# A change to a kernel

A Trainium2 kernel in Tile. Each change is traced through the code before it is run; then its result is given, and at the end why.

## The inputs

From the reference program:

~~~python
D_MODEL = 1024
BATCH = 1
SEQ = 512
DEPTH = 2
GRID_W = 64
CTX_LEN = 256
EPS = 1e-6
ATT_HEADS = 6
ATT_KV_HEADS = 2
HEAD_DIM = 64
ATT_W = ATT_HEADS * HEAD_DIM
KV_W = ATT_KV_HEADS * HEAD_DIM
ROPE_AXIS_DIM = HEAD_DIM // 2
ROPE_THETA = 10000.0
Q_BLOCK = 128
SSD_HEADS = 6
SSD_HEAD_DIM = 64
SSD_W = SSD_HEADS * SSD_HEAD_DIM
SSD_GROUPS = 2
SSD_STATE = 64
SSD_CONV = 3
SSD_CHUNK = 128
SSD_CONV_CH = SSD_W + 2 * SSD_GROUPS * SSD_STATE
HY_W = 256
HY_ORDER = 2
HY_SHORT = 3
HY_BANDS = 16
HY_POS_DIM = 1 + 2 * HY_BANDS
HY_FILTER_HID = 64
HY_FAST_DECAY = 0.3
HY_SLOW_DECAY = 1.5
HY_TARGET = 1e-2
MIX_W = ATT_W + SSD_W + HY_W
D_IN = ATT_W + 2 * KV_W + SSD_W + SSD_CONV_CH + 2 * SSD_HEADS + (HY_ORDER + 1) * HY_W
N_EXPERTS = 16
N_GROUPS = 4
EXPERTS_PER_GROUP = N_EXPERTS // N_GROUPS
GROUP_SCORE_TOPK = 2
TOP_K = 2
D_FF = 256
kernel_name = 'hybrid_ssd_hyena_gqa_moe_prefix_dit'
~~~

The reference program's inputs, by name, type and shape:

~~~text
x: float32 [1, 512, 1024]
c: float32 [1, 1024]
ctx: float32 [1, 256, 1024]
c_ctx: float32 [1024]
w_mod: float32 [2, 1024, 6144]
b_mod: float32 [2, 6144]
g_mix: float32 [2, 1024]
g_ffn: float32 [2, 1024]
w_in: float32 [2, 1024, 2444]
q_norm: float32 [2, 64]
k_norm: float32 [2, 64]
ssd_conv_w: float32 [2, 3, 640]
ssd_conv_b: float32 [2, 640]
ssd_dt_bias: float32 [2, 2, 6]
ssd_a_log: float32 [2, 2, 6]
ssd_d: float32 [2, 6]
ssd_norm: float32 [2, 384]
hy_conv_w: float32 [2, 3, 768]
hy_conv_b: float32 [2, 768]
hy_w1: float32 [2, 33, 64]
hy_b1: float32 [2, 64]
hy_freq: float32 [2, 64]
hy_w2: float32 [2, 64, 64]
hy_b2: float32 [2, 64]
hy_w3: float32 [2, 64, 1024]
hy_bias: float32 [2, 2, 256]
w_out: float32 [2, 1024, 1024]
w_router: float32 [1024, 16]
router_bias: float32 [16]
w_gate: float32 [2, 16, 1024, 256]
w_up: float32 [2, 16, 1024, 256]
w_down: float32 [2, 16, 256, 1024]
g_final: float32 [1024]
~~~

## The kernel

This version passes the check below. Parts that the changes do not touch are left out, as marked.

~~~python
import math
from contextlib import ExitStack
import numpy as np
import concourse.bass as bass
import concourse.tile as tile
from concourse import mybir
F32 = mybir.dt.float32
F32R = mybir.dt.float32r
BF16 = mybir.dt.bfloat16
I32 = mybir.dt.int32
AF = mybir.ActivationFunctionType
OP = mybir.AluOpType
AX = mybir.AxisListType
P = 128
D = 1024
NLAT = 512
NCTX = 256
NT = NLAT + NCTX
TL = NLAT // P
TA = NT // P
DEPTH = 2
EPS = 1e-6
NE = 16
HD = 64
MAGIC = 12582912.0
COL_HY, COL_XBC, COL_Z, COL_Q, COL_KV, COL_DT = 1676, 1024, 640, 0, 384, 1664
WI_HY, WI_XBC, WI_Z = 0, 6 * 1024, 11 * 1024
WI_Q = 14 * 1024
WI_KV = WI_Q + 8 * 384
WI_N = WI_KV + 8 * 268
C_ID, C_TF, C_TB, C_TS, C_ONE = 0, 128, 256, 384, 512
C_COS, C_SIN = 640, 768
C_I16, C_R16 = 896, 912
C_G4, C_R4 = 928, 932
C_ETH = 936
C_GM = 952
C_OV = C_GM
C_IO = C_OV + 16
C_TK = C_IO + P
C_TI = C_TK + TA
C_G2 = C_TI + 36
C_N = C_G2 + 6
V_C = 0
V_L = 16
VL_GM, VL_GF, VL_BM, VL_XW, VL_XB, VL_HW, VL_HB, VL_SN, VL_SD = 0, 8, 16, 64, 79, 84, 102, 108, 111
VL_N = 114
R_Q, R_K, R_DTB, R_AL = 0, 64, 128, 140
RL_N = 152
R_RB = DEPTH * RL_N
R_N = R_RB + NE
RE, HE = 8, 12
PW = (0.7, 1.5)
RW = (0.5, 0.5)
FW = (1, 1, 2)
NS = 1
KD = (6, 2)
NPE = (6, 3)
def tile_kernel(tc, I, out, dbg=None):
    nc = tc.nc
    es = ExitStack()
    ACT, DVE, POOL, PE, SP = nc.scalar, nc.vector, nc.gpsimd, nc.tensor, nc.sync
    const = es.enter_context(tc.tile_pool(name="const", bufs=1))
    sm = es.enter_context(tc.tile_pool(name="sm", bufs=3))
    psum = es.enter_context(tc.tile_pool(name="psum", bufs=5, space=bass.MemoryType.PSUM))
    turn = [0]
    def bank(dt=F32, kind="a"):
        if kind is None:
            turn[0] += 1
            kind = "aababaab"[turn[0] % 8]
        return psum.tile([P, 512], dt, name="bank", tag=kind, bufs=5 if kind == "a" else 3)
    def dump(name, ap):
        if dbg is not None and name in dbg:
            SP.dma_start(dbg[name], ap)
    def f(ap):
        return ap.bitcast(F32)
    vec = const.tile([P, V_L + DEPTH * VL_N], F32, name="vec")
    SP.dma_start(vec, I["vec"])
    cst = const.tile([P, C_N], F32, name="cst")
    SP.dma_start(cst, I["cst"])
    row = const.tile([P, R_N], F32, name="row")
    wr = const.tile([P, 8, 32], F32, name="wr")
    ident = cst[:, C_ID:C_ID + P]
    identr = const.tile([P, P], F32R, name="identr")
    ACT.copy(identr, ident)
    trib = const.tile([P, 2, P], BF16, name="trib")
    DVE.tensor_copy(trib[:, 0], cst[:, C_TS:C_TS + P])
    DVE.tensor_copy(trib[:, 1], cst[:, C_ONE:C_ONE + P])
    eps = const.tile([P, 1], F32, name="eps")
# ... lines 89 to 95 left out
    kd[0, 1] = tc.dram_tile([2, 1, P, 1024], F32, name="kd0c")
    ar = [tc.dram_tile([TA * 12, P], F32, name=f"ar{l}") for l in range(DEPTH)]
    def lv(l, o, n=1):
        return vec[:, V_L + l * VL_N + o:V_L + l * VL_N + o + n]
    def split(pool, src, hi, lo, lo_eng=None):
        ACT.copy(hi, src)
        (lo_eng or DVE).tensor_sub(lo, src, f(hi))
    def split_in(pool, nm, n, src, raws, his, lo_eng=None):
        raw = pool.tile([P, n], F32, name=f"r{nm}", tag=f"r{nm}", bufs=raws)
        w = src.shape[-1]
        SP.dma_start(raw[:, 0:w], src)
        hi = pool.tile([P, n], F32R, name=f"h{nm}", tag=f"h{nm}", bufs=his)
        lo = pool.tile([P, n], F32R, name=f"l{nm}", tag=f"l{nm}", bufs=his)
        split(pool, raw[:, 0:w], hi[:, 0:w], lo[:, 0:w], lo_eng)
        return hi, lo
    def mm3(o, lh, ll, rh, rl, start, stop):
        PE.matmul(o, lh, rh, start=start, stop=False)
        PE.matmul(o, lh, rl, start=False, stop=False)
        PE.matmul(o, ll, rh, start=False, stop=stop)
    c32 = const.tile([P, 8, 32], F32, name="c32")
# ... lines 116 to 118 left out
    mcol = [const.tile([P, 48, 2], F32, name=f"mcol{l}") for l in range(DEPTH)]
    def adaln(l, c0, c1, wp, mb=6):
        for ch in range(c0, c1):
            ps = bank(kind="b")
            for h in range(4):
                raw = wp.tile([P, 2, 256], F32, name="mraw", tag="mraw", bufs=mb)
                SP.dma_start(raw, I["wm"][l, :, ch, h])
                for j in range(2):
                    k = 2 * (h % 2) + j
                    PE.matmul(ps[32 * k:32 * k + 32, 0:256], c32[:, 2 * h + j], raw[:, j], start=(h < 2),
                              stop=(h >= 2))
            ms = sm.tile([P, 256], F32, name="ms", bufs=1)
            DVE.tensor_copy(ms, ps[:, 0:256])
            pt = bank(kind="b")
            for j in range(2):
                PE.transpose(pt[:, P * j:P * j + P], ms[:, j * P:(j + 1) * P], ident)
            DVE.tensor_reduce(mcol[l][:, 2 * ch:2 * ch + 2, :],
                              pt[:, 0:256].rearrange("p (j k v) -> p j v k", j=2, k=4)[:, :, 0:2], axis=AX.X,
                              op=OP.add)
# ... lines 138 to 140 left out
    ab = [const.tile([P, 2, 2, 8], F32, name=f"ab{l}") for l in range(DEPTH)]
    def affine(l, which):
        g = lv(l, VL_GM if which == 0 else VL_GF, 8)
        s0 = 8 if which == 0 else 32
        for v in range(2):
            DVE.scalar_tensor_tensor(ab[l][:, which, v], mcol[l][:, s0:s0 + 8, v], 1.0, g, OP.add, OP.mult)
    def bcast(dst, col):
        for h in range(2):
            ps = bank(kind=None)
            for k in range(4):
                PE.transpose(ps[:, k * P:(k + 1) * P], col(4 * h + k).to_broadcast([P, P]), ident)
            (ACT.copy if h else DVE.tensor_copy)(dst[:, 512 * h:512 * h + 512], ps)
    def sine(dst, ps, n, rows, b, fr, pool):
        a = pool.tile([P, 512], F32, name="sina", tag="s512", bufs=6)
        k = pool.tile([P, 512], F32, name="sink", tag="s512", bufs=6)
        a, k = a[0:rows, 0:n], k[0:rows, 0:n]
        DVE.tensor_scalar(a, ps, b, fr, OP.add, OP.mult)
        DVE.tensor_scalar(k, a, 1.0 / (2 * math.pi), MAGIC, OP.mult, OP.add)
        DVE.tensor_scalar(k, k, -MAGIC, None, OP.add)
        DVE.scalar_tensor_tensor(a, k, -6.28125, a, OP.mult, OP.add)
        DVE.scalar_tensor_tensor(a, k, -(2 * math.pi - 6.28125), a, OP.mult, OP.add)
        DVE.tensor_scalar(a, a, 3.1415925, -3.1415925, OP.min, OP.max)
        ACT.activation(dst, a, AF.Sin)
    def load_dft(pool, c, apart=False):
        n = 2 if c == 0 else 1
        fh = pool.tile([P, n, 4, n * P], F32R, name=f"fh{c}", tag=f"fh{c if apart else 0}")
        fl = pool.tile([P, n, 4, n * P], F32R, name=f"fl{c}", tag=f"fl{c if apart else 0}")
        nm = "dftl" if c == 0 else "dftc"
        POOL.dma_start(fh.rearrange("p a b c -> p (a b c)"), I[nm][0])
        POOL.dma_start(fl.rearrange("p a b c -> p (a b c)"), I[nm][1])
        return fh, fl
    def load_inv(pool, c):
        n = 2 if c == 0 else 1
        gh = pool.tile([P, n, 2, n * P], F32R, name="gh", tag="gh")
        gl = pool.tile([P, n, 2, n * P], F32R, name="gl", tag="gl")
        nm = "invl" if c == 0 else "invc"
        POOL.dma_start(gh.rearrange("p a b c -> p (a b c)"), I[nm][0])
        POOL.dma_start(gl.rearrange("p a b c -> p (a b c)"), I[nm][1])
        return gh, gl
    def filters(pool):
        w1 = pool.tile([33, DEPTH, 64], F32, name="w1")
        w2 = pool.tile([64, DEPTH, P], F32, name="w2")
        hv = pool.tile([P, DEPTH, 3], F32, name="hv")
        ft = pool.tile([33, 768], F32, name="ft")
# ... lines 185 to 189 left out
        win = pool.tile([P, 6, 256], F32, name="win")
        dft = {}
        for l in range(DEPTH):
            cs = (0, 1) if l == 0 else (0,)
            bias = pool.tile([1, 512], F32, name="bias")
            SP.dma_start(bias, I["hy_bias"][l])
            w3 = pool.tile([P, 1024], F32, name="w3", tag="K", bufs=2)
# ... lines 197 to 200 left out
            for c in cs:
                L = 512 if c == 0 else 256
# ... lines 203 to 205 left out
                h1 = pool.tile([64, 512], F32, name="h1", tag="s512", bufs=6)
# ... lines 207 to 210 left out
                h2 = pool.tile([P, 512], F32, name="h2", tag="s512", bufs=6)
                sine(h2[:, 0:L], ps[:, 0:L], L, P, hv[:, l, 1:2], hv[:, l, 2:3], pool)
                hs[c] = pool.tile([P, 512], F32R, name=f"hs{c}")
# ... lines 214 to 216 left out
            wsd = pool.tile([P, 2, 512], F32, name="wsd", tag="K", bufs=2)
            POOL.tensor_add(wsd[:, 0], w3[:, 0:512], w3[:, 512:1024])
            POOL.tensor_sub(wsd[:, 1], w3[:, 0:512], w3[:, 512:1024])
            w3h = pool.tile([P, 2, 512], F32R, name="w3h")
            w3l = pool.tile([P, 2, 512], F32R, name="w3l")
            split(pool, wsd, w3h, w3l, POOL)
            yield
            for c in cs:
                n = 2 if c == 0 else 1
                L = n * 256
# ... lines 227 to 229 left out
                for o in range(2):
                    SDh = pool.tile([P, 4, 2, 256], F32R, name="SDh")
                    SDl = pool.tile([P, 4, 2, 256], F32R, name="SDl")
                    for i in range(2 * n):
# ... lines 234 to 239 left out
                        sd = pool.tile([P, 2, 256], F32, name="sd", tag="s512", bufs=6)
# ... lines 241 to 250 left out
                    for kt in range(n):
                        K = pool.tile([P, 4, 256], F32, name="K", tag="K", bufs=2)
                        for s in range(2):
# ... lines 254 to 261 left out
                            ot = pool.tile([P, 256], F32, name="ot", bufs=2)
# ... lines 263 to 270 left out
    def rstd_of(xt, scr):
        ss = sm.tile([P, 1], F32, name="ss")
        ACT.activation(scr, xt, AF.Square, accum_out=ss)
        rs = sm.tile([P, 1], F32, name="rs")
        ACT.activation(rs, ss, AF.Sqrt, bias=eps, scale=1.0 / D)
        DVE.reciprocal(rs, rs)
        return rs
    def to_features(l, v, xn, pool, hh, hl):
        n = len(xn) * P
        for k in range(8):
            ps = bank(kind=None)
            for t in range(len(xn)):
                PE.transpose(ps[:, t * P:(t + 1) * P], xn[t][:, k * P:(k + 1) * P], ident)
            hf = pool.tile([P, 512], F32, name="hf", bufs=2)
            DVE.tensor_scalar(hf[:, 0:n], ps[:, 0:n], ab[l][:, 0, v, k:k + 1], mcol[l][:, k, v:v + 1],
                              OP.mult, OP.add)
            s = slice(v * NLAT, v * NLAT + n)
            ACT.copy(hh[:, k, s], hf[:, 0:n])
            POOL.tensor_sub(hl[:, k, s], hf[:, 0:n], f(hh[:, k, s]))
    def norm1(pool, hh, hl):
        for v, t0, nt in ((0, 0, TL), (1, TL, TA - TL)):
            xn = []
            for t in range(nt):
                xt = pool.tile([P, D], F32, name="xt", bufs=2)
                SP.dma_start(xt, I["xin"][(t0 + t) * P:(t0 + t + 1) * P])
                xs = pool.tile([P, D], F32, name="xs", bufs=4)
# ... lines 297 to 301 left out
            yield
    def wload(wp, l, off, n, nm="w", raws=2, his=2):
        return split_in(wp, nm, 1072, I["wi"][l, :, off:off + n], raws, his)
    def proj_feat(wp, l, off, hh, hl, use, filler=None):
        wh, wl = wload(wp, l, off, 1024)
        for c, t0, n in ((0, 0, NLAT), (1, NLAT, NCTX)):
            if not use[c]:
                continue
            ps = bank(kind="b")
            for k in range(8):
                if filler and c == 0 and k in (0, 4):
                    filler(1)
                s = slice(k * P, (k + 1) * P)
                mm3(ps[:, 0:n], wh[:, s], wl[:, s], hh[:, k, t0:t0 + n], hl[:, k, t0:t0 + n], k == 0, k == 7)
            yield c, ps[:, 0:n], n
    def conv(dst, ps, n, w, b):
        ACT.activation(dst, ps, AF.Identity, bias=b, scale=w[:, 1:2])
        DVE.scalar_tensor_tensor(dst[:, 1:n], ps[:, 0:n - 1], w[:, 0:1], dst[:, 1:n], OP.mult, OP.add)
        DVE.scalar_tensor_tensor(dst[:, 0:n - 1], ps[:, 1:n], w[:, 2:3], dst[:, 0:n - 1], OP.mult, OP.add)
    def to_tokens(src, n, cb, par, ps):
        for jt in range(n):
            PE.transpose(ps[:, jt * P:(jt + 1) * P], src[:, par + jt * 256:par + jt * 256 + 255:2], ident)
    def hy_proj(l, wp, hh, hl, pool, u, filler):
        use = (True, l == 0)
        for c in range(2 if l == 0 else 1):
            n = 2 if c == 0 else 1
            u[c] = (pool.tile([P, 2, n, 256], F32R, name=f"zh{c}"), pool.tile([P, 2, n, 256], F32R, name=f"zl{c}"),
                    pool.tile([P, 2, n, 256], F32, name=f"x1{c}"), pool.tile([P, 2, n * 256], F32, name=f"x2{c}"))
        for b in range(6):
            cb = b % 2
            for c, ps, m in proj_feat(wp, l, WI_HY + b * 1024, hh, hl, use, filler):
# ... lines 333 to 340 left out
                d = wp.tile([P, 512], F32, name="ud", tag="ud", bufs=2)
# ... lines 342 to 356 left out
    def hy_conv(l, c, u, pool, mix, t0):
        n = 2 if c == 0 else 1
        W = n * 256
# ... lines 360 to 362 left out
        for o in range(2):
            yh = pool.tile([P, 2, 4, 256], F32R, name="yh", tag="yh")
            yl = pool.tile([P, 2, 4, 256], F32R, name="yl", tag="yl")
            for kt in range(n):
                K = pool.tile([P, 4, 256], F32, name="Kt", tag="Kt")
                SP.dma_start(K.rearrange("p a b -> p (a b)"), kd[l, c][o, kt])
                Z = pool.tile([P, 4, 256], F32, name="Z", tag="Z")
                for s in range(2):
# ... lines 371 to 377 left out
                    ot = pool.tile([P, 256], F32, name="zo", tag="zo", bufs=2)
# ... lines 379 to 384 left out
                t2 = pool.tile([P, 2, 256], F32, name="t2", tag="t2")
                t3 = pool.tile([P, 2, 256], F32, name="t3", tag="t3")
# ... lines 387 to 401 left out
            def inv_mat(par, kt, s):
                if par == 0:
                    return gh[:, kt, s], gl[:, kt, s]
                return fh[:, kt, 2 * s + 1], fl[:, kt, 2 * s + 1]
# ... lines 406 to 422 left out
            for par in range(2):
# ... lines 424 to 431 left out
                zz = pool.tile([P, 512], F32, name="zz", tag="zz", bufs=2)
# ... lines 433 to 440 left out
            if o == 1:
                for cb in range(2):
# ... lines 443 to 445 left out
                    DVE.tensor_mul(mix[:, cb, t0:t0 + 256].rearrange("p (j q) -> p q j", q=2),
                                   ps[:, 0:256].rearrange("p (q j) -> p q j", q=2),
                                   x2[:, cb].rearrange("p (j q) -> p q j", q=2))
    def ssd_proj(l, wp, hh, hl, xb, filler):
        for b in range(5):
            for c, ps, n in proj_feat(wp, l, WI_XBC + b * 1024, hh, hl, (True, l == 0 or b < 4), filler):
                s = slice(0, NLAT) if c == 0 else slice(NLAT, NT)
                conv(xb[:, b, s], ps, n, lv(l, VL_XW + 3 * b, 3), lv(l, VL_XB + b))
            yield
    def z_proj(l, wp, hh, hl, z, filler):
        for b in range(3):
            for c, ps, n in proj_feat(wp, l, WI_Z + b * 1024, hh, hl, (True, l == 0), filler):
                s = slice(0, NLAT) if c == 0 else slice(NLAT, NT)
                ACT.copy(z[:, b, s], ps)
            yield
    def ssd_coef(l, dtr, pool):
        n12 = [P, TA, 12]
        rl = l * RL_N
        x = pool.tile(n12, F32, name="dx")
        DVE.tensor_add(x, dtr, row[:, rl + R_DTB:rl + R_DTB + 12].unsqueeze(1).to_broadcast(n12))
        e = pool.tile(n12, F32, name="de")
        DVE.scalar_tensor_tensor(e, x, -1.0, x, OP.mult, OP.min)
        ACT.activation(e, e, AF.Exp)
        v = pool.tile(n12, F32, name="dv")
        DVE.tensor_scalar(v, e, 1.0, None, OP.add)
        d = pool.tile(n12, F32, name="dd")
        DVE.tensor_scalar(d, v, 1.0, None, OP.subtract)
        m = pool.tile(n12, F32, name="dm")
# ... lines 474 to 481 left out
        dt = pool.tile(n12, F32, name="dt")
        DVE.scalar_tensor_tensor(dt, x, 0.0, v, OP.max, OP.add)
        a = pool.tile([P, 12], F32, name="da")
        ACT.activation(a, row[:, rl + R_AL:rl + R_AL + 12], AF.Exp)
        dA = pool.tile(n12, F32, name="dA")
# ... lines 487 to 493 left out
        ac = pool.tile(n12, F32, name="ac")
        for g in range(2):
            ACT.copy(ac[:, :, 6 * g:6 * g + 6], av[:, g])
        tot = pool.tile(n12, F32, name="tot")
        ACT.copy(tot, tv)
        ea = pool.tile(n12, F32, name="ea")
        ACT.activation(ea, ac, AF.Exp)
        we = pool.tile(n12, F32, name="we")
# ... lines 502 to 504 left out
        dec = pool.tile(n12, F32, name="dec")
        ACT.activation(dec, tot, AF.Exp)
        ld = pool.tile(n12, F32, name="ld")
# ... lines 508 to 511 left out
    def ssd_states(l, xb, dtr, pool):
# ... lines 513 to 518 left out
        at = pool.tile([72, P], F32, name="act")
        ACT.copy(at, ps[0:72, 0:P])
        SP.dma_start(ar[l], at)
        xt = pool.tile([P, TA, 384], F32, name="xtok")
        ct = pool.tile([P, TA, P], F32, name="ctok")
        full = list(range(TL)) + ([4, 5] if l == 0 else [])
        H = {c: pool.tile([P, 6, HD], F32, name=f"H{c}") for c in range(TA)}
        orders = ([4, 5, 0, 1, 2, 3], [5, 4, 3, 2, 1, 0])
        rows = (slice(0, 64), slice(64, 128))
        for i, c in enumerate([4, 5, 0, 3, 1, 2]):
# ... lines 529 to 533 left out
            bt = pool.tile([P, P], F32, name="bt", bufs=2)
            DVE.tensor_copy(bt, ps[:, 384:512])
            xw = pool.tile([P, 2, 6, HD], F32, name="xw", tag="ce", bufs=2)
# ... lines 537 to 553 left out
        hx = pool.tile([P, 2, 6, HD], F32, name="hx", tag="ce", bufs=2)[:, 0]
# ... lines 555 to 561 left out
    def ssd(l, xb, z, st, pool, mix):
        n = NT if l == 0 else NLAT
        xt, ct, H, ld, ea = st
# ... lines 565 to 568 left out
        for c in full:
            s = slice(c * P, (c + 1) * P)
            G = pool.tile([P, 12, P], F32, name="G", bufs=2)
# ... lines 572 to 579 left out
            W = G[:, 0:6]
# ... lines 581 to 588 left out
            ce = pool.tile([P, 6, 2, HD], F32, name="ce", tag="ce", bufs=2)
# ... lines 590 to 594 left out
            cT = pool.tile([P, 6, P], F32, name="cT")
# ... lines 596 to 615 left out
        nt = len(full)
        ps = bank()
        for c in full:
            s = slice(c * P, (c + 1) * P)
            sq = pool.tile([P, 3, P], F32, name="sq", tag="ce", bufs=2)
# ... lines 621 to 624 left out
        rs = pool.tile([P, 2 * TA], F32, name="rsg")
# ... lines 626 to 637 left out
    def qkv(l, wp, hh, hl, qr, dtr, vt):
# ... lines 639 to 650 left out
        for b in range(3):
            for c, ps, n in proj_feat(wp, l, WI_Q + b * 1024, hh, hl, (True, l == 0)):
                d = wp.tile([P, 512], F32, name="qd", tag="ud", bufs=2)
# ... lines 654 to 660 left out
    def rotate(l, qr, pool, QT, KT):
        rl = l * RL_N
        tab = {}
        for nm, o in (("q", R_Q), ("k", R_K)):
            g = row[:, rl + o:rl + o + HD]
            gc = pool.tile([P, TL, HD], F32, name=f"gc{nm}")
            gs = pool.tile([P, TL, HD], F32, name=f"gs{nm}")
# ... lines 668 to 679 left out
        ss = pool.tile([P, TA, 8], F32, name="qss")
        if l:
            POOL.memset(ss, 1.0)
        for t in range(TA):
            lo, h0 = (0, 0) if t < nq else (384, 6)
            sq = pool.tile([P, 8, HD], F32, name="qsq", tag="qn", bufs=2)
# ... lines 686 to 690 left out
        for t in range(TA):
            h0 = 0 if t < nq else 6
            nh = 8 - h0
            qn = pool.tile([P, 8, HD], F32, name="qn", tag="qn", bufs=2)
            DVE.tensor_mul(qn[:, h0:8], qr[:, t, 64 * h0:512].rearrange("p (h d) -> p h d", d=HD),
                           ss[:, t, h0:8].unsqueeze(2).to_broadcast([P, nh, HD]))
            qf = pool.tile([P, 8, HD], F32, name="qf")
            for nm, a, b in (("q", 0, 6), ("k", 6, 8)):
# ... lines 699 to 702 left out
                if t < TL:
                    DVE.tensor_mul(qf[:, a:b], qn[:, a:b], gc[:, t].unsqueeze(1).to_broadcast([P, m, HD]))
                    rt = pool.tile([P, 6, HD], F32, name="rt")
# ... lines 706 to 711 left out
            qs = pool.tile([P, 6, 2, HD], F32R, name="qs")
            ks = pool.tile([P, 2, 2, 2, HD], F32R, name="ks")
# ... lines 714 to 734 left out
    def attention(l, QT, KT, vt, pool, mix):
        def scores(h, q0, nqt, k0, nkt):
# ... lines 737 to 739 left out
            for i in range(nqt):
# ... lines 741 to 748 left out
                mx = sm.tile([P, 2], F32, name="mx", bufs=4)
# ... lines 750 to 755 left out
                pt = pool.tile([P, 768], F32, name="pt", bufs=5)
                su = sm.tile([P, 2], F32, name="su", bufs=4)
# ... lines 758 to 766 left out
        def head(h, q0, nqt, k0, nkt):
# ... lines 768 to 771 left out
            for kt in range(nkt):
# ... lines 773 to 775 left out
                ph = pool.tile([P, 512], F32, name="ph", bufs=2)
# ... lines 777 to 789 left out
    def out_proj(l, wp, mix, pool, lg):
        nt = TA if l == 0 else TL
# ... lines 792 to 795 left out
        src = I["xin"] if l == 0 else xd
        bc = {}
        def gates(v):
            bc[v] = [pool.tile([P, D], F32, name=f"{nm}{v}") for nm in ("G1", "A2", "B2")]
            bcast(bc[v][0], lambda k: mcol[l][:, 16 + k, v:v + 1])
            bcast(bc[v][1], lambda k: ab[l][:, 1, v, k:k + 1])
            bcast(bc[v][2], lambda k: mcol[l][:, 24 + k, v:v + 1])
        def first(t):
            G1, A2, B2 = bc[0 if t < TL else 1]
            s = slice(t * P, (t + 1) * P)
            mh = pool.tile([P, 8, P], F32R, name="mh", bufs=2)
            ml = pool.tile([P, 8, P], F32R, name="ml", bufs=2)
# ... lines 808 to 810 left out
            xt = pool.tile([P, D], F32, name="ox", bufs=2)
            SP.dma_start(xt, src[s])
            for half in range(2):
# ... lines 814 to 819 left out
                tm = pool.tile([P, 512], F32, name="otm", bufs=2)
# ... lines 821 to 823 left out
            h2 = pool.tile([P, D], F32, name="h2", bufs=2)
# ... lines 825 to 829 left out
        def second(t, h2):
            hT = pool.tile([P, 8, P], F32, name="h2T")
# ... lines 832 to 839 left out
            lt = sm.tile([P, P], F32, name="lt", bufs=2)
# ... lines 841 to 855 left out
    def route(l, nt, lg, pool):
        sh = [P, nt, NE]
        sel = pool.tile(sh, F32, name="sel")
        DVE.tensor_add(sel, lg, row[:, R_RB:R_RB + NE].unsqueeze(1).to_broadcast(sh))
        s4 = sel.rearrange("p t (g e) -> p (t g) e", e=4)
        pr = pool.tile([P, nt * 4, 6], F32, name="pr")
# ... lines 862 to 864 left out
        grp = pool.tile([P, nt, 4], F32, name="grp")
        DVE.tensor_reduce(grp.rearrange("p t g -> p (t g)"), pr, axis=AX.X, op=OP.max)
        def first_max(x, n, rev, nm):
            mx = pool.tile([P, nt], F32, name=f"mx{nm}")
            DVE.tensor_reduce(mx, x, axis=AX.X, op=OP.max)
            eq = pool.tile([P, nt, n], F32, name=f"eq{nm}")
            DVE.tensor_tensor(eq, x, mx.unsqueeze(2).to_broadcast([P, nt, n]), OP.is_equal)
            rv = cst[:, rev:rev + n].unsqueeze(1).to_broadcast([P, nt, n])
            DVE.tensor_mul(eq, eq, rv)
            DVE.tensor_reduce(mx, eq, axis=AX.X, op=OP.max)
            DVE.tensor_tensor(eq, mx.unsqueeze(2).to_broadcast([P, nt, n]), rv, OP.is_equal)
            return eq
        og = first_max(grp, 4, C_R4, "g")
        mk = pool.tile(sh, F32, name="mk")
        DVE.tensor_scalar(mk.rearrange("p t (g e) -> p t g e", e=4),
                          og.unsqueeze(3).to_broadcast([P, nt, 4, 4]), 1.0, 1e30, OP.subtract, OP.mult)
        sm1 = pool.tile(sh, F32, name="sm1")
        DVE.tensor_add(sm1, sel, mk)
        o1 = first_max(sm1, NE, C_R16, "a")
        DVE.scalar_tensor_tensor(sm1, o1, -3e30, sm1, OP.mult, OP.add)
        o2 = first_max(sm1, NE, C_R16, "b")
        wt = pool.tile([P, 3, nt], F32, name="wt")
        tp = pool.tile(sh, F32, name="tp")
# ... lines 888 to 894 left out
        oh = pool.tile(sh, BF16, name="oh")
# ... lines 896 to 901 left out
        base = pool.tile([P, nt + 1, NE], F32, name="base")
# ... lines 903 to 907 left out
        r = pool.tile(sh, F32, name="r")
        DVE.tensor_add(r, base[:, 0:nt], rk.rearrange("p (t e) -> p t e", t=nt))
        ge = pool.tile([P, NE, 6], F32, name="ge")
        DVE.tensor_tensor(ge, cnt.unsqueeze(2).to_broadcast([P, NE, 6]),
                          cst[:, C_ETH:C_ETH + 6].unsqueeze(1).to_broadcast([P, NE, 6]), OP.is_gt)
        ov = pool.tile([P, NE], F32, name="ov")
        DVE.tensor_reduce(ov, ge, axis=AX.X, op=OP.add)
        on = pool.tile([P, NE], F32, name="on")
# ... lines 916 to 918 left out
        cf = pool.tile([P, nr], F32, name="cf")
        DVE.tensor_tensor_scan(cf, on[:, 0:nr], fl, 0.0, OP.mult, OP.add)
        pos = pool.tile([P, NE], F32, name="pos")
# ... lines 922 to 925 left out
        df = pool.tile([P, nr], F32, name="df")
# ... lines 927 to 929 left out
        eq = pool.tile([P, nr, nr], F32, name="eqr")
# ... lines 931 to 933 left out
        er = pool.tile([P, nr], F32, name="er")
        DVE.tensor_reduce(er, eq, axis=AX.X, op=OP.add)
        eri = pool.tile([P, nr], I32, name="eri")
        DVE.tensor_copy(eri, er)
        db = pool.tile([P, NE], F32, name="db")
# ... lines 939 to 941 left out
        oi = pool.tile([P, NE], F32, name="oi")
        DVE.tensor_tensor_scan(oi, on, ov, 0.0, OP.mult, OP.add)
        ob = pool.tile([P, NE], F32, name="ob")
        DVE.tensor_sub(ob, oi, ov)
        DVE.tensor_sub(ob, ob, db)
        d = pool.tile([P, NE], F32, name="dlt")
# ... lines 948 to 951 left out
        l1 = pool.tile(sh, F32, name="l1")
        DVE.tensor_scalar(l1, r, 128.0, -128.0 * 15, OP.is_lt, OP.mult)
        l2 = pool.tile(sh, F32, name="l2")
# ... lines 955 to 959 left out
        sl = pool.tile([P, 2, nt], F32, name="sl")
# ... lines 961 to 966 left out
        gt = pool.tile([P, ns, ntile + 1], F32, name="gt")
        DVE.tensor_tensor(gt, sf.unsqueeze(2).to_broadcast([P, ns, ntile + 1]),
                          cst[:, C_TI:C_TI + ntile + 1].unsqueeze(1).to_broadcast([P, ns, ntile + 1]), OP.is_ge)
        ix = pool.tile([P, ns], F32, name="ix")
        DVE.tensor_reduce(ix, gt, axis=AX.X, op=OP.add)
        DVE.tensor_scalar(ix, ix, -1.0, -128.0, OP.add, OP.mult)
        DVE.tensor_add(ix, ix, sf)
        os_ = pool.tile([P, ns, P], BF16, name="os")
        DVE.tensor_tensor(os_, ix.unsqueeze(2).to_broadcast([P, ns, P]),
                          cst[:, C_IO:C_IO + P].unsqueeze(1).to_broadcast([P, ns, P]), OP.is_equal)
        gp = pool.tile([P, ns, 2, ntile], BF16, name="gp")
# ... lines 978 to 987 left out
        tf = pool.tile([P, 2, ntile], F32, name="tf")
        DVE.tensor_copy(tf.rearrange("p a i -> p (a i)"), ps[:, 0:2 * ntile])
        tk = pool.tile([P, ntile], I32, name="tk")
        mark = DVE.tensor_add(tk, tf[:, 0], tf[:, 1])
        g3 = pool.tile([P, ns, 3, ntile], BF16, name="g3")
        wr_ = pool.tile([P, ns], F32, name="wrest")
        wf = wt[:, 0:2].rearrange("p j t -> p (j t)")
        for a in range(3):
            wb = pool.tile([P, ns], BF16, name=f"wb{a}")
# ... lines 997 to 1004 left out
        ws = pool.tile([P, ntile], F32, name="wsl")
        DVE.tensor_reduce(ws, ps[:, 0:3 * ntile].rearrange("p (a i) -> p i a", a=3), axis=AX.X, op=OP.add)
        si = pool.tile([P, 2, nt], I32, name="si")
        DVE.tensor_copy(si, sl)
        cm = pool.tile([P, nov, NE], F32, name="cm")
        DVE.tensor_tensor(cm, oi.unsqueeze(1).to_broadcast([P, nov, NE]),
                          cst[:, C_OV:C_OV + nov].unsqueeze(2).to_broadcast([P, nov, NE]), OP.is_le)
        eo = pool.tile([P, nov], F32, name="eo")
        DVE.tensor_reduce(eo, cm, axis=AX.X, op=OP.add)
        DVE.tensor_scalar(eo, eo, 15.0, None, OP.min)
        ei = pool.tile([P, nov + 1], I32, name="ei")
        DVE.tensor_copy(ei[:, 0:nov], eo)
        DVE.tensor_copy(ei[:, nov:nov + 1], oi[:, NE - 1:NE])
        return tk, si, ws, eri, ei, nov, mark
    def expert_weights(l, e, wp, n_pool=2):
        for j in range(6):
            src = (I["we"][l, e, :, j] if isinstance(e, int)
                   else I["we"][l, bass.ds(e, 1), :, j].rearrange("o p f -> p (o f)"))
            yield split_in(wp, "e", 1024, src, RE, HE, POOL if j >= 6 - n_pool else None)
    def expert_in(i, w, gen, tk, pool):
        xg = pool.tile([P, D], F32, name="xg", bufs=2)
        POOL.indirect_dma_start(out=xg, out_offset=None, in_=hd,
                                in_offset=bass.IndirectOffsetOnAxis(ap=tk[:, i:i + 1], axis=0))
        w.extend(gen)
        xh = pool.tile([P, 8, P], F32R, name="xh", bufs=2)
        xl = pool.tile([P, 8, P], F32R, name="xl", bufs=2)
        for a in range(2):
            ps = bank(kind=None)
            for j in range(4):
                PE.transpose(ps[:, j * P:(j + 1) * P], xg[:, (4 * a + j) * P:(4 * a + j + 1) * P], ident)
            o = slice(4 * a, 4 * a + 4)
            ACT.copy(xh[:, o].rearrange("p a b -> p (a b)"), ps)
            DVE.tensor_sub(xl[:, o].rearrange("p a b -> p (a b)"), ps, f(xh[:, o]).rearrange("p a b -> p (a b)"))
        return i, w, xh, xl, bank(kind=None)
    def expert_up(st, k0, k1, pool):
        i, w, xh, xl, ps = st
        for k in range(k0, k1):
            wh, wl = w[k // 2]
            ws = slice((k % 2) * 512, (k % 2 + 1) * 512)
            mm3(ps, xh[:, k], xl[:, k], wh[:, ws], wl[:, ws], k == 0, k == 7)
        if k1 < 8:
            return None
        g = pool.tile([P, 256], F32, name="g", bufs=2)
        ACT.activation(g, ps[:, 0:256], AF.Silu)
        DVE.tensor_mul(g, g, ps[:, 256:512])
        return g
    def expert_mid(g, pool):
        ps = bank(kind=None)
        for j in range(2):
            PE.transpose(ps[:, j * P:(j + 1) * P], g[:, j * P:(j + 1) * P], ident)
        gh = pool.tile([P, 2, P], F32R, name="gh2", bufs=2)
        gl = pool.tile([P, 2, P], F32R, name="gl2", bufs=2)
        ACT.copy(gh.rearrange("p a b -> p (a b)"), ps[:, 0:256])
        DVE.tensor_sub(gl.rearrange("p a b -> p (a b)"), ps[:, 0:256], f(gh).rearrange("p a b -> p (a b)"))
        return gh, gl
    def expert_down(st, gh, gl, pool, ws, gate):
        i, w = st[0], st[1]
        y = pool.tile([P, D], F32, name="y", bufs=2)
        for half in range(2):
            ps = bank(kind=None)
            hs = slice(512 * half, 512 * half + 512)
            for k in range(2):
                wh, wl = w[4 + k]
                mm3(ps, gh[:, k], gl[:, k], wh[:, hs], wl[:, hs], k == 0, k == 1)
            if gate is not None:
                DVE.scalar_tensor_tensor(y[:, hs], ps, ws[:, i:i + 1], gate[:, hs], OP.mult, OP.mult)
            elif half:
                ACT.activation(y[:, hs], ps, AF.Copy, scale=ws[:, i:i + 1])
            else:
                DVE.tensor_scalar(y[:, hs], ps, ws[:, i:i + 1], None, OP.mult)
        ACT.dma_start(ybuf[i * P:(i + 1) * P], y)
    def experts(l, jobs, tk, ws, gate, wp, pool, mark=None):
        last = None
        for n, (tiles, e) in enumerate(jobs):
            if not isinstance(e, int):
                e = SP.value_load(e, min_val=0, max_val=NE - 1)
            early = mark is not None and n < 2
            gen = expert_weights(l, e, wp, NPE[n] if early else 2)
            with tc.issue_after(mark.ins) if early else ExitStack():
                w = list(gen) if early else [next(gen)]
            for i in tiles:
                st = expert_in(i, w, gen, tk, pool)
                expert_up(st, 0, 4, pool)
                if last:
                    mid = expert_mid(last[1], pool)
                g = expert_up(st, 4, 8, pool)
                if last:
                    expert_down(last[0], *mid, pool, ws, gate)
                last = st, g
        expert_down(last[0], *expert_mid(last[1], pool), pool, ws, gate)
    def stream(l, nt, order, pool):
        xt = [pool.tile([P, D], F32, name=f"xf{t}") for t in range(nt)]
        G2 = {}
        if l == 0:
            for v in range(2):
                G2[v] = pool.tile([P, D], F32, name=f"G2_{v}")
                bcast(G2[v], lambda k: mcol[l][:, 40 + k, v:v + 1])
        for t in order:
            SP.dma_start(xt[t], xd[t * P:(t + 1) * P])
        return xt, G2
    def combine(l, order, si, xt, G2, pool, hh=None, hl=None):
        if l:
            gf = pool.tile([P, D], F32, name="gf")
            SP.dma_start(gf, I["g_final"].to_broadcast([P, D]))
        for t in order:
            s = slice(t * P, (t + 1) * P)
            ya = pool.tile([P, D], F32, name="ya", bufs=len(order))
            yb = pool.tile([P, D], F32, name="yb", bufs=len(order))
            for j, y in ((0, ya), (1, yb)):
                POOL.indirect_dma_start(out=y, out_offset=None, in_=ybuf,
                                        in_offset=bass.IndirectOffsetOnAxis(ap=si[:, j, t:t + 1], axis=0))
            if l:
                DVE.tensor_add(xt[t], xt[t], ya)
                DVE.tensor_add(xt[t], xt[t], yb)
            else:
                DVE.tensor_add(ya, ya, yb)
                DVE.tensor_mul(ya, ya, G2[0 if t < TL else 1])
                DVE.tensor_add(xt[t], xt[t], ya)
            rs = rstd_of(xt[t], yb)
            if l == 0:
                SP.dma_start(xd[s], xt[t])
                ACT.activation(xt[t], xt[t], AF.Copy, scale=rs)
                if t == TL - 1:
                    to_features(1, 0, xt[0:TL], pool, hh, hl)
                elif t == TA - 1:
                    to_features(1, 1, xt[TL:TA], pool, hh, hl)
            else:
                DVE.scalar_tensor_tensor(yb, xt[t], rs, gf, OP.mult, OP.mult)
                SP.dma_start(out[s], yb)
    def opened(name, bufs=1, side="left"):
        g = tc.tile_pool(name=name, bufs=bufs, side=side, reuse_waits="tile")
        return g.__enter__(), lambda: g.__exit__(None, None, None)
    def weave(*gens, stop=None):
        live, got, due = list(range(len(gens))), None, [0.0] * len(gens)
        while live:
            for i in list(live):
                due[i] += gens[i][1]
                while due[i] >= 1:
                    due[i] -= 1
                    try:
                        got = next(gens[i][0]) or got
                    except StopIteration:
                        live.remove(i)
# ... lines 1148 to 1151 left out
    for l in range(DEPTH):
        nt = TA if l == 0 else TL
        nq = 2 if l == 0 else 1
        if l == 0:
            mxa, close_mxa = opened("mxa", side="right")
            md, close_md = opened("mod", side="right")
            hp, close_hp = opened("hT", side="right")
            hh = hp.tile([P, 8, NT], F32R, name="hh")
            hl = hp.tile([P, 8, NT], F32R, name="hl")
        mixa = mxa.tile([P, 3, NT], F32, name="mixa")
        vp, close_vp = opened("vt")
        vt = vp.tile([P, TA, 2, HD], F32, name="vt")
        dtr = vp.tile([P, TA, 12], F32, name="dtr")
# ... lines 1165 to 1168 left out
            def shifts():
                for c in range(8):
                    adaln(0, c, c + 1, mp)
                    yield
# ... lines 1173 to 1182 left out
        wp, close_wp = opened("win", 2, side="right")
        qp, close_qp = opened("qr", side="right")
        qr = qp.tile([P, TA, 512], F32, name="qr")
# ... lines 1186 to 1192 left out
        QT = ak.tile([P, 6, NT], F32R, name="QT")
        KT = ak.tile([P, 2, 2, NT], F32R, name="KT")
        rp, close_rp = opened("rot")
        fill = iter([(0, c) for c in range(8, 24)] + [(1, c) for c in range(24)] if l == 0 else [])
        def filler(n):
            for _ in range(n):
                for m, c0 in fill:
                    adaln(m, c0, c0 + 1, md, 3)
                    break
        u = {}
        xb = xp.tile([P, 5, NT], F32, name="xb")
        def projections():
            yield from ssd_proj(l, wp, hh, hl, xb, filler)
            yield from hy_proj(l, wp, hh, hl, hy0, u, filler)
# ... lines 1207 to 1211 left out
        if l == 0:
            zt = am.tile([P, 256], F32, name="zt")
# ... lines 1214 to 1221 left out
        z = zp.tile([P, 3, NT], F32, name="z")
# ... lines 1223 to 1227 left out
        mixs = mx2.tile([P, 3, NT], F32, name="mixs")
        mixh = mx2.tile([P, 2, NT], F32, name="mixh")
        hy, close_hy = opened("hy", side="right")
        def convolutions():
            for c in range(nq):
                for _ in hy_conv(l, c, u[c], hy, mixh, 0 if c == 0 else NLAT):
                    filler(1)
                    yield
        weave((ssd(l, xb, z, st, sp, mixs), 1), (convolutions(), 1))
        if l == 0:
# ... lines 1238 to 1240 left out
            affine(1, 1)
        dump(f"mcol{l}", mcol[l])
        close_hy()
        close_sp()
# ... lines 1245 to 1247 left out
        close_vp()
        for nm, m, k0 in (("a", mixa, 0), ("s", mixs, 3), ("h", mixh, 6)):
            dump(f"mix{nm}{l}", m if l == 0 else m[:, :, 0:NLAT])
        lp, close_lp = opened("lgp")
        lg = lp.tile([P, nt, NE], F32, name="lg")
        wp, close_wp = opened("wo", 4, side="right")
        op, close_op = opened("op", side="right")
        out_proj(l, wp, ((mixa, 0, 3), (mixs, 3, 6), (mixh, 6, 8)), op, lg)
        close_op()
# ... lines 1257 to 1261 left out
        dump(f"lg{l}", lg)
        rt, close_rt = opened("rt", 1)
        gate = None
        if l:
            gate = rt.tile([P, D], F32, name="gate")
            bcast(gate, lambda k: mcol[l][:, 40 + k, 0:1])
        wp, close_wp = opened("w8", 4, side="right")
        mo, close_mo = opened("moe", side="right")
        tk, si, ws, eri, ei, nov, mark = route(l, nt, lg, rt)
        cuts = (0, 2, 5, 8, 11) if l == 0 else (0, 2, 4, 7)
        K = KD[l]
        def further(o0, o1):
            return [([NE + K + o], ei[0:1, o:o + 1]) for o in range(o0, o1)]
        def place(q):
            return [q] + ([NE + q] if q < K else []), q if q < NS else eri[0:1, q - NS:q - NS + 1]
        order = [x for p in zip(range(K), range(K, NE)) for x in p] + list(range(2 * K, NE))
        experts(l, [place(q) for q in order], tk, ws, gate, wp, mo, mark)
        nv = nc.values_load(ei[0:1, nov:nov + 1], min_val=0, max_val=nov)
        for o0, o1 in zip(cuts, cuts[1:]):
            with tc.If(nv > o0):
                experts(l, further(o0, o1), tk, ws, gate, wp, mo)
        close_mo()
        close_wp()
        if l == 0:
            mxa, close_mxa = opened("mxa", side="right")
            hp, close_hp = opened("hT", side="right")
            hh = hp.tile([P, 8, NT], F32R, name="hh")
            hl = hp.tile([P, 8, NT], F32R, name="hl")
        co, close_co = opened("co")
        order = [4, 5, 0, 1, 2, 3][-nt:]
        xt, G2 = stream(l, nt, order, co)
        combine(l, order, si, xt, G2, co, hh, hl)
        close_co()
        close_rt()
        close_lp()
    es.close()
_OUTS = [((1, NLAT, D), "float32")]
def _hi(x):
    u = np.ascontiguousarray(x, np.float32).view(np.uint32).astype(np.uint64)
    r = ((u + 0x7FF + ((u >> 12) & 1)) >> 12) << 12
    return r.astype(np.uint32).view(np.float32)
def _split(x):
    h = _hi(x.astype(np.float32))
    return np.stack([h, _hi((x - h.astype(np.float64)).astype(np.float32))])
def _constants():
# ... lines 1307 to 1315 left out
    ang = np.concatenate([(t // 64).astype(np.float32)[:, None] * inv, (t % 64).astype(np.float32)[:, None] * inv], -1)
    ang = ang.astype(np.float32).reshape(TL, P, 32).transpose(1, 0, 2).reshape(P, 128).astype(np.float64)
    c[:, C_COS:C_COS + 128] = np.cos(ang)
    c[:, C_SIN:C_SIN + 128] = np.sin(ang)
# ... lines 1320 to 1332 left out
    for nm, L in (("l", NLAT), ("c", NCTX)):
# ... lines 1334 to 1336 left out
        F = np.zeros((4, L // 2, L // 2))
# ... lines 1338 to 1353 left out
        order = np.concatenate([np.arange(0, L, 2), np.arange(1, L, 2)])
# ... lines 1355 to 1367 left out
    def blk(c0, n):
        return wk[..., c0:c0 + n].transpose(0, 2, 1, 3).reshape(2, P, 8 * n)
# ... lines 1370 to 1382 left out
    def col(x):
        return np.asarray(x).reshape(-1, P).T
# ... lines 1385 to 1405 left out
def kernel(**inputs):
# ... lines 1407 to 1412 left out
    for name, a in _layout(inputs).items():
        arrays[f"in_{name}_dram"] = a
        aps[name] = nc.dram_tensor(f"in_{name}_dram", a.shape, _mybir.dt.from_np(a.dtype), kind="ExternalInput").ap()
    outs = []
    for i, (shape, dtype) in enumerate(_OUTS):
        dt = _mybir.dt.from_np(np.dtype(dtype))
        outs.append(nc.dram_tensor(f"out_{i}_dram", shape, dt, kind="ExternalOutput").ap())
# ... lines 1420 to 1424 left out
~~~

## The check

Each version is built for the chip and then run in the instruction-level simulator with its race detector on. The run must end, and the outputs must be finite and agree with the reference within bounds. A version can fail by a data race, a semaphore race, a deadlock, NaN or inf, wrong values, a read of memory that it has not written, or a refusal by the build. The simulator fills memory that was never written with NaN and refuses most reads of bytes that still belong to an earlier tile. Tile gives a tile its slot at its first write; tiles of one tag take their slots in the order in which the code first writes them, while other ready work may be reordered; a deadlock over slots is found when the kernel is built. The race detector takes semaphore waits and drains, with what follows from them, as order. Queue order serves between TensorE's matmuls and transposes, except in the row-tile case below; on another engine it does not order a compute instruction's write after an earlier compute instruction's read, whatever the distance. It also counts as data races, when nothing orders them, two engines on one PSUM bank and 32-partition quadrant, reads included; two matmuls from different row tiles of one tiling mode into one bank and quadrant; and two Pool instructions in which different Q7 cores both read or both write the same 16 partitions, the cores being counted from each operand's start partition. A wait on an engine's compute instruction covers its earlier compute instructions. Most reads of SBUF or PSUM bytes last written under another tensor's name are refused, padding included.

## Change 1, to the kernel above

~~~diff
--- before.py
+++ after.py
@@ -100,8 +100,8 @@
     def split(pool, src, hi, lo, lo_eng=None):
         ACT.copy(hi, src)
         (lo_eng or DVE).tensor_sub(lo, src, f(hi))
-    def split_in(pool, nm, n, src, raws, his, lo_eng=None):
-        raw = pool.tile([P, n], F32, name=f"r{nm}", tag=f"r{nm}", bufs=raws)
+    def split_in(pool, nm, n, src, raws, his, lo_eng=None, raw_pool=None):
+        raw = (raw_pool or pool).tile([P, n], F32, name=f"r{nm}", tag=f"r{nm}", bufs=raws)
         w = src.shape[-1]
         SP.dma_start(raw[:, 0:w], src)
         hi = pool.tile([P, n], F32R, name=f"h{nm}", tag=f"h{nm}", bufs=his)
@@ -1020,7 +1020,7 @@
         for j in range(6):
             src = (I["we"][l, e, :, j] if isinstance(e, int)
                    else I["we"][l, bass.ds(e, 1), :, j].rearrange("o p f -> p (o f)"))
-            yield split_in(wp, "e", 1024, src, RE, HE, POOL if j >= 6 - n_pool else None)
+            yield split_in(wp[1], "e", 1024, src, RE, HE, POOL if j >= 6 - n_pool else None, wp[0])
     def expert_in(i, w, gen, tk, pool):
         xg = pool.tile([P, D], F32, name="xg", bufs=2)
         POOL.indirect_dma_start(out=xg, out_offset=None, in_=hd,
@@ -1092,20 +1092,13 @@
                     expert_down(last[0], *mid, pool, ws, gate)
                 last = st, g
         expert_down(last[0], *expert_mid(last[1], pool), pool, ws, gate)
-    def stream(l, nt, order, pool):
-        xt = [pool.tile([P, D], F32, name=f"xf{t}") for t in range(nt)]
-        G2 = {}
-        if l == 0:
-            for v in range(2):
-                G2[v] = pool.tile([P, D], F32, name=f"G2_{v}")
-                bcast(G2[v], lambda k: mcol[l][:, 40 + k, v:v + 1])
+    def stream(order, pool):
+        xt = {}
         for t in order:
+            xt[t] = pool.tile([P, D], F32, name="xf", tag="re", bufs=RE)
             SP.dma_start(xt[t], xd[t * P:(t + 1) * P])
-        return xt, G2
-    def combine(l, order, si, xt, G2, pool, hh=None, hl=None):
-        if l:
-            gf = pool.tile([P, D], F32, name="gf")
-            SP.dma_start(gf, I["g_final"].to_broadcast([P, D]))
+        return xt
+    def combine(l, order, si, xt, gate, pool, hh=None, hl=None):
         for t in order:
             s = slice(t * P, (t + 1) * P)
             ya = pool.tile([P, D], F32, name="ya", bufs=len(order))
@@ -1118,18 +1111,18 @@
                 DVE.tensor_add(xt[t], xt[t], yb)
             else:
                 DVE.tensor_add(ya, ya, yb)
-                DVE.tensor_mul(ya, ya, G2[0 if t < TL else 1])
+                DVE.tensor_mul(ya, ya, gate[0 if t < TL else 1])
                 DVE.tensor_add(xt[t], xt[t], ya)
             rs = rstd_of(xt[t], yb)
             if l == 0:
                 SP.dma_start(xd[s], xt[t])
                 ACT.activation(xt[t], xt[t], AF.Copy, scale=rs)
                 if t == TL - 1:
-                    to_features(1, 0, xt[0:TL], pool, hh, hl)
+                    to_features(1, 0, [xt[i] for i in range(TL)], pool, hh, hl)
                 elif t == TA - 1:
-                    to_features(1, 1, xt[TL:TA], pool, hh, hl)
+                    to_features(1, 1, [xt[i] for i in range(TL, TA)], pool, hh, hl)
             else:
-                DVE.scalar_tensor_tensor(yb, xt[t], rs, gf, OP.mult, OP.mult)
+                DVE.scalar_tensor_tensor(yb, xt[t], rs, gate[1], OP.mult, OP.mult)
                 SP.dma_start(out[s], yb)
     def opened(name, bufs=1, side="left"):
         g = tc.tile_pool(name=name, bufs=bufs, side=side, reuse_waits="tile")
@@ -1261,10 +1254,12 @@
         close_mxa()
         dump(f"lg{l}", lg)
         rt, close_rt = opened("rt", 1)
-        gate = None
+        gate = [rt.tile([P, D], F32, name=f"G2_{v}") for v in range(2)]
+        for v in range(2 - l):
+            bcast(gate[v], lambda k: mcol[l][:, 40 + k, v:v + 1])
         if l:
-            gate = rt.tile([P, D], F32, name="gate")
-            bcast(gate, lambda k: mcol[l][:, 40 + k, 0:1])
+            SP.dma_start(gate[1], I["g_final"].to_broadcast([P, D]))
+        wr8, close_wr8 = opened("w8r")
         wp, close_wp = opened("w8", 4, side="right")
         mo, close_mo = opened("moe", side="right")
         tk, si, ws, eri, ei, nov, mark = route(l, nt, lg, rt)
@@ -1275,11 +1270,16 @@
         def place(q):
             return [q] + ([NE + q] if q < K else []), q if q < NS else eri[0:1, q - NS:q - NS + 1]
         order = [x for p in zip(range(K), range(K, NE)) for x in p] + list(range(2 * K, NE))
-        experts(l, [place(q) for q in order], tk, ws, gate, wp, mo, mark)
+        experts(l, [place(q) for q in order], tk, ws, gate[0] if l else None, (wr8, wp), mo, mark)
+        order = [4, 5, 0, 1, 2, 3][-nt:]
+        xt = stream(order, wr8)
         nv = nc.values_load(ei[0:1, nov:nov + 1], min_val=0, max_val=nov)
-        for o0, o1 in zip(cuts, cuts[1:]):
-            with tc.If(nv > o0):
-                experts(l, further(o0, o1), tk, ws, gate, wp, mo)
+        def rest(j):
+            if j + 1 < len(cuts):
+                with tc.If(nv > cuts[j]):
+                    experts(l, further(cuts[j], cuts[j + 1]), tk, ws, gate[0] if l else None, (wr8, wp), mo)
+                    rest(j + 1)
+        rest(0)
         close_mo()
         close_wp()
         if l == 0:
@@ -1288,10 +1288,9 @@
             hh = hp.tile([P, 8, NT], F32R, name="hh")
             hl = hp.tile([P, 8, NT], F32R, name="hl")
         co, close_co = opened("co")
-        order = [4, 5, 0, 1, 2, 3][-nt:]
-        xt, G2 = stream(l, nt, order, co)
-        combine(l, order, si, xt, G2, co, hh, hl)
+        combine(l, order, si, xt, gate, co, hh, hl)
         close_co()
+        close_wr8()
         close_rt()
         close_lp()
     es.close()
~~~

### Trace

1. The diff, hunk by hunk.
 - `split_in` takes `raw_pool`; only the F32 raw tile (tag `re`) can move to it.
 - `expert_weights` unpacks `wp[1]` (tags `he`, `le`) and `wp[0]` (tag `re`).
 - `stream` makes `xt` a dict of [P, 1024] F32 tiles in tag `re`, `bufs=RE` = 8. G2 and `gf` leave `co`.
 - `combine` multiplies by `gate[...]`, lists `xt` for `to_features`, and uses `gate[1]` at l = 1.
 - `rt` gets two [P, D] gate tiles. A left pool `w8r` opens after `rt`.
 - `experts` receives `(wr8, wp)`; `stream` runs before `nv` is loaded; four (l = 0) or three (l = 1) sequential Ifs become nested.
 - `close_wr8` comes after `close_co`.

2. Arguments. Both `experts` calls pass `(wr8, wp)`, and `wp` is used inside only through `expert_weights`. `wload` still calls `split_in` with six arguments, so `raw_pool` is None and its raw stays in its own pool. The signature order `n_pool → lo_eng, wp[0]` puts POOL or None in `lo_eng` and the pool in `raw_pool`. The arguments match.

3. Gate contents. At l = 0, `range(2 - l)` is v = 0, 1, and both get `bcast` of `mcol[0]` columns 40..47. These come from `adaln(0, 20..23)`. The `fill` list holds (0, 8..23) before every (1, c), and `affine(1, 1)`, printed earlier in the l = 0 pass, reads `mcol[1]` columns 32..39 from chunks 16..19 of layer 1. So the layer 0 chunks precede this new, earlier read in the code. At l = 1, v = 0 only; `gate[1]` is filled over all 1024 columns by the `g_final` DMA. Every later read, `gate[0 if t < TL else 1]`, `gate[1]`, and `gate[0] if l else None`, has a writer. At l = 0 experts get None, as before. The lambda's `v` is consumed inside the same trip.

4. Does a longer-lived `xt` starve the raws? There are 8 slots in `re`. Main experts: 16 jobs of 6 raws, each released after the ACT copy and the subtraction. Then six first writes (l = 0, order 4, 5, 0, 1, 2, 3) take six slots until `combine`, after the Ifs. A further expert asks for six raws with two slots left: raw 0 and raw 1 take them, raw 2 needs raw 0's readers to end. Those readers are the ACT copy and the subtraction into `he` and `le` tiles, 12 slots each, two experts' worth. Neither needs `combine`. Slots come from a free pool and not by rotation, so a slot held by `xt` is not demanded. At l = 1 four are held and four remain. Hi/lo pairs of the last main expert are freed by its `expert_down`, emitted before the Ifs. No cycle is formed; the load path only runs with less overlap.

5. Do `xt` tiles keep their data through the Ifs? Each is live until its last reader in `combine`, so no conditional raw gets its slot. Each is fully written by `SP.dma_start(xt[t], xd[...])`, [128, 1024] against 4096-byte slots, the same size as the raws. The dependency on earlier raw readers is tracked by tile history, with semaphores placed by the scheduler. Nothing is read outside the written bytes.

6. `xd` moved read. At l = 0 its rows were stored in `out_proj` (partly left out), and the experts store only `ybuf`. The next store is `SP.dma_start(xd[s], xt[t])` in `combine`, which depends on `xt[t]` having loaded. At l = 1 `out_proj` stores the rows again, and `combine` stores only `out`. Reading before the Ifs returns the same values. The Trainium skill on DMA Bandwidth & Descriptors says issue order does not order two DMAs, so the wait is needed; tracked DRAM-tile dependencies supply it.

7. Nested Ifs, l = 0, cuts (0, 2, 5, 8, 11). `rest(0)` tests nv > 0 and runs 0..1; `rest(1)` nv > 2 runs 2..4; `rest(2)` nv > 5 runs 5..7; `rest(3)` nv > 8 runs 8..10; `rest(4)` stops since 5 < 5 is false. nv = 0 skips all, nv = 4 runs two levels, nv = 11 runs four. Since the cuts rise, a false outer test implies false inner ones, so the executed set equals the sequential one. The inner If is last in its parent, and parent tiles have no accessor after it, so their slots need nothing from beyond the inner block. `experts` creates a fresh `last` per call.

8. Pool stacking. Left: `lgp`, `rt`, `w8r`, `co`; closed `co`, `w8r`, `rt`, `lgp`. Right: `w8`, `moe`, closed in reverse. `rt` receives route tiles while `w8r` is above it; `w8` likewise got its tiles with `moe` above it, and addresses are assigned at scheduling. The order is consistent.

9. Space at l = 0 in the experts, in bytes per partition.
 - const printed: 992 + 4576 + 1280 + 1024 + 512 + 512 + 32 + 1024 + 768 + 256 = 10976.
 - sm printed: 1024 + 96 + 96 + 128 + 128 + 1024 = 2496. lgp: 384.
 - rt with nt = 6, ns = 12, nov = 11 and ntile = 16 + 6 + 11 = 33: large items os 3072, g3 2400, gt 1632, gp 1600, eqr 928, cm 704; with all the printed small ones about 17568. Gates: 8192.
 - w8r: 8 × 4096 = 32768. w8: 24 × 4096 = 98304.
 - moe: xg, xh, xl, y 8192 each, g, gh2, gl2 2048 each = 38912.
 Sum: 209600, against about 208 KiB. About 3200 remain. Unprinted const, sm and route tiles are not known, but the printed lines show a fit. At l = 1 the route tiles are smaller with the same 8192 of gates.

10. Space in `combine`, l = 0: 13856 + 25760 + 32768 + co (24576 + 24576 + 4096 = 53248) + mxa 9216 + hT 49152 = 184000. This fits easily.

11. PSUM turns. `bcast` twice at l = 0 adds four `kind=None` turns before the experts and removes four after them, so expert banks shift tags in "aababaab". Each bcast bank is freed by its copy, and in code order each expert's `expert_up` accumulator is held over at most `expert_mid`'s one bank. With 5 and 3 slots, no accumulator waits on a later one, and no bank is shared by two live tiles.

12. `combine` operands. `to_features` uses `len(xn)` and `xn[t]`, so the lists of 4 and 2 serve; at t = 5 tiles 4 and 5 are scaled, at t = 3 tiles 0..3 are. `DVE.tensor_mul(ya, ya, gate[...])` has SBUF operands, all from partition 0, as has the final `scalar_tensor_tensor`. Legal.

13. Weighing. No certain fault emerged. The riskiest new access is the `re` write inside the Ifs beside six live `xt` tiles; free-pool slots and the self-contained readers in `split` close it. The residual risks are the margin of about 3200 bytes with unprinted tiles, a build refusal, and slot handling around the Ifs, a deadlock. The forecast is that the version passes.

Verdict before the run: it passes the check (chance of passing: 77 in 100).

### Result

The version deadlocked.

~~~text
DeadlockException: Deadlock detected!
Tile re_9250 (needed by I-9240, BassTileConditionalBlock from kernel.py::1279) is waiting for a slot of tag 're' (without tag= or offset=, a tile's tag is its name) of pool 'w8r' (bufs=8); only 6 of that tag's slots are held (by xf_9214, xf_9216, xf_9218, xf_9220, xf_9222, xf_9224), but this control-flow block can't start until as many are free as its body uses.
If the tiles on a line above must be live at the same time, raise bufs= for their tag or give some of them another tag.
  line 1419, in kernel: with _tile.TileContext(nc) as tc:
~~~

## Trying a fix

The message says that the conditional block cannot start: six of the eight `re` slots of `w8r` are held by `xf` tiles, and the block needs as many free as its body uses. `xt = stream(order, wr8)` writes six tiles at l = 0, whose last readers are in `combine`, behind the Ifs. `further(0, 2)` loads two experts, 12 raws, so the body uses the whole tag: 8 wanted, 2 free. Step 4 let the raws recycle two slots one by one, but a block needs its count free on entry. Sharing `re` set this off. The body needs slots that no `xf` holds. Eight more raws cost 32768 bytes, above the about 3200 left. Dividing the present eight, six for main raws and `xf`, two for conditional raws, keeps the early loads; moving `stream` behind the Ifs would lose them.

~~~diff
--- before.py
+++ after.py
@@ -49,5 +49,5 @@
 R_RB = DEPTH * RL_N
 R_N = R_RB + NE
-RE, HE = 8, 12
+RE, RF, HE = 6, 2, 12
 PW = (0.7, 1.5)
 RW = (0.5, 0.5)
@@ -1021,5 +1021,5 @@
             src = (I["we"][l, e, :, j] if isinstance(e, int)
                    else I["we"][l, bass.ds(e, 1), :, j].rearrange("o p f -> p (o f)"))
-            yield split_in(wp[1], "e", 1024, src, RE, HE, POOL if j >= 6 - n_pool else None, wp[0])
+            yield split_in(wp[1], "e", 1024, src, wp[2], HE, POOL if j >= 6 - n_pool else None, wp[0])
     def expert_in(i, w, gen, tk, pool):
         xg = pool.tile([P, D], F32, name="xg", bufs=2)
@@ -1261,4 +1261,5 @@
             SP.dma_start(gate[1], I["g_final"].to_broadcast([P, D]))
         wr8, close_wr8 = opened("w8r")
+        wrf, close_wrf = opened("w8f")
         wp, close_wp = opened("w8", 4, side="right")
         mo, close_mo = opened("moe", side="right")
@@ -1271,5 +1272,5 @@
             return [q] + ([NE + q] if q < K else []), q if q < NS else eri[0:1, q - NS:q - NS + 1]
         order = [x for p in zip(range(K), range(K, NE)) for x in p] + list(range(2 * K, NE))
-        experts(l, [place(q) for q in order], tk, ws, gate[0] if l else None, (wr8, wp), mo, mark)
+        experts(l, [place(q) for q in order], tk, ws, gate[0] if l else None, (wr8, wp, RE), mo, mark)
         order = [4, 5, 0, 1, 2, 3][-nt:]
         xt = stream(order, wr8)
@@ -1278,7 +1279,8 @@
             if j + 1 < len(cuts):
                 with tc.If(nv > cuts[j]):
-                    experts(l, further(cuts[j], cuts[j + 1]), tk, ws, gate[0] if l else None, (wr8, wp), mo)
+                    experts(l, further(cuts[j], cuts[j + 1]), tk, ws, gate[0] if l else None, (wrf, wp, RF), mo)
                     rest(j + 1)
         rest(0)
+        close_wrf()
         close_mo()
         close_wp()
~~~

The conditional raws now use two slots of `w8f`, all free on entry, while `xf` fills at most six in `w8r`. Raw space stays 6 + 2 slots, 32768 bytes. Raws are released by their own splits, so two slots still advance. The risk is a second fault that the first hid: nested blocks may count the 12 `he` and `le` slots of their parent as held, or the unprinted tiles may exceed the margin. A pass is likelier than not. Chance of passing: 77 in 100.

The patched version passed the check.

The run confirms the split between `w8r` and `w8f`, and that the nested blocks build; the patched version was not run on a chip. It shows no entry count: "8 wanted" is inferred from 12 raws over eight slots. The patch cures the fault. It gives up raw slots, eight to six for main experts and to two for conditional ones, so the order it adds is that a raw waits for a slot sooner. Calling `stream` after `rest(0)` was another place.

## Why change 1 failed

The rule that decides the case comes from the message: a control-flow block waits until as many slots of a tag are free as its whole body uses. Before the change `xt` lay in `co`, opened after the Ifs, so no tile live across a block held a raw slot. The build stops while ordering instructions, so no program exists.

The trace in hindsight. Step 4 went wrong: "two slots left: raw 0 and raw 1 take them, raw 2 needs raw 0's readers to end." It recycled slots one by one inside the If, as in straight code, and assumed without checking that a block may begin with two free. Its conclusions "a slot held by `xt` is not demanded" and "No cycle is formed" fell with that. Tile schedules everything in an `If` as a discrete unit, so slots held across it deserved a count against the body's use. The printed lines gave the numbers: `RE` = 8, the tiles of `stream` at l = 0, and six raws for each of the two or three experts of a level.

Step 5's "no conditional raw gets its slot" was true and was half of the fault. Step 7 judged the nested Ifs by their conditions and tile lifetimes, and step 8 judged the pools by their order; neither counted slots at block entry. The patched version passed with the Ifs still nested, so the nesting was not the fault. Step 13 named "slot handling around the Ifs, a deadlock" only as a residual risk, after step 4 had dismissed it. Its sentence that free-pool slots and the readers in `split` "close it" was false for the same reason as step 4: neither frees a slot that `xt` holds when the block has to start.

To carry over. When a change makes tiles that are live across a `tc.If`, and that its body does not use, share a tag with tiles allocated inside it, subtract the held slots from `bufs` and compare the rest with the slots of that tag, at most `bufs`, that the whole body uses, because the block can't start until as many are free as its body uses.
